# A change to a kernel

A Trainium2 kernel in raw Bass. Each change is traced through the code before it is run; then its result is given, and at the end why.

## The inputs

From the reference program:

~~~python
D_MODEL = 1024
BATCH = 1
SEQ = 512
DEPTH = 2
HEAD_DIM = 64
N_HEADS_A = 8
N_HEADS_B = 8
N_KV_HEADS_B = 2
DILATED_BRANCHES = ((128, 1), (512, 4), (2048, 16))
WINDOW_B = 128
REL_BUCKETS = 32
REL_MAX_DIST = 1024
N_REL_HEADS = N_HEADS_A + N_HEADS_B
D_ATTN_IN = (3 * N_HEADS_A + N_HEADS_B + 2 * N_KV_HEADS_B) * HEAD_DIM
D_ATTN_OUT = (N_HEADS_A + N_HEADS_B) * HEAD_DIM
RWKV_HEAD = 64
RWKV_HEADS = D_MODEL // RWKV_HEAD
DECAY_LORA = 64
AAA_LORA = 64
GATE_LORA = 128
D_FF = 4 * D_MODEL
N_ATTN_LAYERS = (DEPTH + 1) // 2
N_RWKV_LAYERS = DEPTH // 2
NORM_EPS = 1e-6
GN_EPS = 64e-5
NEG_INF = -1e30
F32 = jnp.float32
DEPTH_2 = 1
PLE_DIM = 256
S5_WIDTH = 512
S5_GROUP = 16
S5_GROUPS = S5_WIDTH // S5_GROUP
S5_STATE = 64
S5_DT_MIN = 1e-3
S5_DT_MAX = 1e-1
LRU_WIDTH = 1280
LRU_HEADS = 10
LRU_HEAD_DIM = LRU_WIDTH // LRU_HEADS
LRU_C = 8.0
CONV_WIDTH = 4
IN_COLS = 2 * S5_WIDTH + 2 * LRU_WIDTH + 2 * D_MODEL
_drawn_inputs = setup_inputs
def setup_inputs(seed=0):
    out = dict(first_inputs(seed))
    for name, value in second_inputs(seed + 1).items():
        if name != "x":
            out[name + "_2"] = value
    return out
def setup_inputs(seed=0):
    import zlib
    import numpy as np
    out = dict(_drawn_inputs(seed))
    spreads = {}
    factors = {'attn_sink': 8.0,
     'rk_gn_b': 4.613,
     'rk_w1': 5.709,
     'rk_w2': 6.013,
     's5_a_re_2': 64.0,
     's5_a_im_2': 37.576,
     's5_log_dt_2': 45.056,
     's5_b_re_2': 52.864,
     's5_b_im_2': 54.632,
     's5_c_re_2': 52.768,
     's5_c_im_2': 51.952,
     'conv_b_2': 5.697,
     'lru_b_a_2': 44.761,
     'lru_b_x_2': 8.0,
     'g_post_2': 2.849}
    for name, (base, spread) in spreads.items():
        noise = np.random.default_rng([zlib.crc32(name.encode()), seed]).standard_normal(out[name].shape)
        drawn = base * np.exp(spread * noise) if base else spread * noise
        out[name] = __import__('jax').numpy.asarray(drawn.astype(out[name].dtype))
    for name, factor in factors.items():
        out[name] = (out[name] * factor).astype(out[name].dtype)
    return out
~~~

## The kernel

This version passes the check below. Parts that the changes do not touch are left out, as marked.

~~~python
from contextlib import ExitStack
import numpy as np
import concourse.bass as bass
from concourse import mybir
P = 128
SEQ = 512
D = 1024
DT = D // P
FF = 4 * D
FT = FF // P
HEAD = 64
NORM_EPS = 1e-6
GN_EPS = 64e-5
NEG = -1e30
ARENA = 30800
UPB = 8
RING = 4
AHEAD = 2
BLOCK = UPB * P
CH = 64
# ... lines 21 to 24 left out
XT = S5W // P
# ... lines 26 to 35 left out
SINK_W = 3 * P + SEQ
# ... lines 37 to 44 left out
DENSE = [
    ("qk", 13, DT), ("v", 5, DT), ("attn_out", DT, DT),
    ("up0a", FT // 2, DT), ("down0a", DT, FT // 2), ("up0b", FT // 2, DT), ("down0b", DT, FT // 2),
    ("r", DT, DT), ("lora_w", 1, DT), ("k", DT, DT), ("lora_a", 1, DT), ("lora_g", 2, DT), ("rv", DT, DT), ("o", DT, DT),
    ("up1a", FT // 2, DT), ("down1a", DT, FT // 2), ("up1b", FT // 2, DT), ("down1b", DT, FT // 2),
    ("w_in", 2 * XT + 2 * LT + 2 * DT, DT), ("lru", 2 * LT, 1), ("glu", 2 * XT, XT), ("w_bs", DT, XT), ("w_bl", DT, LT), ("w_out", DT, DT), ("ple", DT, PLE // P), ("gate", DT, DT),
# ... lines 51 to 57 stand in the diff
    for name, n, k in DENSE:
        first_block[name], first_tile[name] = len(last_tile), tile
        units = n * k
        for b in range(-(-units // UPB)):
            last = min(units, (b + 1) * UPB) - 1
# ... lines 63 to 69 left out
FIRST_BLOCK, FIRST_TILE, LAST_TILE, SPLIT_COUNT, LEAD_COUNT = plan()
SHAPE = {name: (n, k) for name, n, k in DENSE}
NBLOCKS = len(LAST_TILE)
IN_TILES = ([("s5x", x) for x in range(XT)] + [("lrux", x) for x in range(LT)] + [("gs", x) for x in range(DT)]
# ... lines 74 to 79 stand in the diff
WIDE = 3
# ... lines 81 to 96 stand in the diff
_at = 0
for _name, _n in [("norm_g", 8 * DT), ("mu_prev", 6 * DT), ("mu_next", 6 * DT), ("k_k", DT), ("k_a", DT),
                  ("r_k", DT), ("gn_w", DT), ("gn_b", DT), ("w0", 2 * DT), ("a0", 2 * DT), ("g_pre", DT),
                  ("g_post", DT), ("a_re", ST), ("a_im", ST), ("log_dt", ST), ("s5_d", XT),
# ... lines 101 to 113 left out
def constants():
# ... lines 115 to 123 left out
    row, col = np.arange(CH)[:, None], np.arange(CH)[None, :]
# ... lines 125 to 152 left out
def program(nc, t, out):
    ctx = ExitStack()
    with ctx:
# ... lines 156 to 158 left out
        def sem(name):
            if name not in sems:
                sems[name] = ctx.enter_context(nc.semaphore(name))
            return sems[name]
        def rounded(name, buf, width, first=0, dtype=F32R):
            return nc.alloc_sbuf_tensor_at(name, [P, width], dtype, offset=nc.lookup_mloc(buf).addr + 4 * first)
# ... lines 165 to 172 left out
        sq = sb("sq", 2 * SEQ)
        spare = sb("spare", SEQ)
        small = sb("small", 64)
        der = sb("der", 6 * DT + DT + 8 * ST + 2 * LT)
        s5c = sb("s5c", ST * 2 * 32)
        arena = sb("arena", ARENA)
        ps = ctx.enter_context(nc.psum_tensor("ps", [P, 8 * SEQ], F32))
        lines_dram = nc.dram_tensor("bias_lines", [16, 2 * SEQ], F32)
        tables_dram = nc.dram_tensor("s5_tables", [ST, P, 2 * SEQ], F32)
        top = [0]
        def take(width):
            a = arena[:, top[0]:top[0] + width]
            top[0] += width
            assert top[0] <= ARENA, top[0]
            return a
        def take_rounded(name, width):
            take(width)
            return rounded(name, arena, width, top[0] - width)
# ... lines 191 to 193 left out
        def bank(b, width=SEQ):
            return ps[:, b * SEQ:b * SEQ + width]
        def out_bank(name, j):
            return bank(j if LEAD <= j < LED.get(name, 0) else (FIRST_TILE[name] + j) % 2)
        def tile(buf, i):
            return buf[:, bass.ts(i, SEQ)]
        def u_tile(i, shift=0):
            return u[:, bass.ds(i * PAD + 1 + shift, SEQ)]
        def u_lo_tile(i):
            return u_lo[:, bass.ds(i * PAD + 1, SEQ)]
        def col(name, i=0):
            return cols[:, bass.ds(COLS[name] + i, 1)]
        def const(name, i=0, width=P):
            return consts[:, CONSTS[name] + i * width:CONSTS[name] + (i + 1) * width]
        def square_tile(n, x):
# ... lines 209 to 215 stand in the diff
            return a.rearrange("p (c s) -> p c s", c=NCH)
        def columns_of_level(a, l, h):
            return a.rearrange("p (b h w) -> p b h w", h=2, w=1 << l)[:, :, h, :]
# ... lines 219 to 227 left out
        def derived(at, n=1):
            return der[:, at:at + n]
        wbuf = take(DT * SEQ)
# ... lines 231 to 235 left out
        bias = [take(SINK_W) for _ in range(4)]
# ... lines 237 to 243 left out
        attnT_lo = rounded("attnT_lo", arena, DT * SEQ, bias0 - DT * SEQ)
        attnT_hi = rounded("attnT_hi", arena, DT * SEQ, top[0] - DT * SEQ)
        s5_in = arena[:, bias0:bias0 + ST * 64]
        s5_t = [arena[:, bias0 + ST * (64 + 32 * n):bias0 + ST * (96 + 32 * n)] for n in range(2)]
# ... lines 248 to 254 stand in the diff
        top[0] = stage0
        rT = wbuf
        y_lo = rounded("y_lo", arena, DT * SEQ)
        k_mix_hi = rounded("k_mix_hi", arena, DT * SEQ, top[0])
# ... lines 259 to 270 left out
        mixes = [mix_r, kTr, mix_k, mix_r, vTr, mix_k]
        mix_parts = {0: (r_mix_hi, r_mix_lo), 2: (k_mix_hi, k_mix_lo)}
        top[0] = pair0
# ... lines 274 to 300 left out
        top[0] = stage0
        in_u_hi = rounded("in_u_hi", arena, DT * SEQ)
# ... lines 303 to 350 left out
        y_ready, y_taken = sem("y_ready"), sem("y_taken")
# ... lines 352 to 354 left out
        def _(sp):
# ... lines 356 to 399 left out
            def load_bias(i, half):
                for e in range(2):
                    head = i * 2 + e if half == 0 else i + 8 + 4 * e
                    src = bass.AP(lines_dram, head * (2 * SEQ), [[1, P], [1, SINK_W]])
# ... lines 404 to 429 left out
            sp.wait_ge(sem("sq_used"), means_before(9))
# ... lines 431 to 448 left out
        def _(pe):
# ... lines 450 to 509 left out
            def mean_square(n, x):
                pe.wait_ge(sem("sq_ready"), DT * n + x + 1)
# ... lines 512 to 526 stand in the diff
                def all_but_last(j):
                    if j == DT - 1:
                        pe.wait_ge(sem("sq_summed"), sums_before(n + 1))
# ... lines 530 to 535 stand in the diff
                        pe.wait_ge(sem("sq_summed"), sums_before(n + 1))
                        pe.wait_ge(sem("rms_ready"), n)
                        mean_columns(square_tile(n, 0), True, True)
# ... lines 539 to 541 left out
            def split_tile(n):
                def ready(x):
                    pe.wait_ge(sem("u_split"), DT * n + x + 1)
# ... lines 545 to 610 left out
            pe.wait_ge(y_taken, FIRST_TILE["attn_out"])
# ... lines 612 to 621 left out
            dense("attn_out", lambda x: (tile(attnT_hi, x), tile(attnT_lo, x)),
                  rhs_ready=lambda j, x: pe.wait_ge(sem("attn_split"), 2 * (x % 4) + x // 4 + 1) if j == 0 else None,
                  midway=summed_squares(1))
            mean_square(1, DT - 1)
            spread_root(1)
            def mlp(n, first_norm):
                def up(part, **kw):
                    dense(f"up{n}{part}", lambda x: (tile(mlp_u_hi, x), u_lo_tile(x)), **kw)
                def down(half, **kw):
                    dense(f"down{n}{'ab'[half]}", lambda x: (tile(mid_hi, x), tile(mid_lo, x)), rhs_ready=lambda j, x: (
                        pe.wait_ge(sem("mid_split"), FT * n + FT // 2 * half + x + 1) if j == 0 else None), **kw)
# ... lines 633 to 645 stand in the diff
                    pe.wait_ge(sem("kk_clamped"), x - 1)
                nc.tensor.matmul(bank(4 + x % 2), const("head_sum"), sq[:, x % 2 * SEQ:(x % 2 + 1) * SEQ],
                                 start=True, stop=True).then_inc(sem("kk_summed"), 1)
# ... lines 649 to 661 left out
            first, last = (lambda per, c=0: c), (lambda per, c=0: (DT - 1) * per + c)
# ... lines 663 to 669 left out
            for m, (name, _) in enumerate(MIXES):
                def mix_ready(x):
                    pe.wait_ge(sem("mixed"), DT * m + x + 1)
# ... lines 673 to 678 left out
                    pe.wait_ge(sem("mix_split"), DT * (m // 2) + x + 1)
# ... lines 680 to 701 left out
            def each_scored(d, F):
                for c in range(NCH):
                    for e in range(2):
                        rows, crossed, at = slice(e * HEAD, (e + 1) * HEAD), slice((1 - e) * HEAD, (2 - e) * HEAD), slice(c * CH, (c + 1) * CH)
# ... lines 706 to 710 left out
            def each_turned_al(d, F, v=None):
                for c in range(NCH):
                    for e in range(2):
                        rows, crossed, at = slice(e * HEAD, (e + 1) * HEAD), slice((1 - e) * HEAD, (2 - e) * HEAD), slice(c * CH, (c + 1) * CH)
# ... lines 715 to 720 left out
            def last_half(d, l):
                for c in range(NCH):
                    for e in range(2):
                        rows, crossed, at = slice(e * HEAD, (e + 1) * HEAD), slice((1 - e) * HEAD, (2 - e) * HEAD), slice(c * CH, (c + 1) * CH)
                        mm = nc.tensor.matmul(columns_of_level(B[d][rows, at], l, 1 - d), R[d]["TT"][rows, at],
                                              columns_of_level(R[d]["X"][rows, at], l, 1 - d), start=True, stop=True)
# ... lines 727 to 752 left out
            def pair(parity, n, prev, nxt):
# ... lines 754 to 796 left out
                            each_half(B[d], R[d]["TT"], R[d]["X"], l, 1 - d).then_inc(sem("dt_ready"), 1)
# ... lines 798 to 846 left out
                        mm = nc.tensor.matmul(O[d][rows, at], R[d]["S"][rows, at], F[d]["ro"][rows, at],
                                              start=False, stop=True, skip_group_check=True)
                    return mm
                def read_by_outputs(d):
                    for j in range(1, NCH):
                        _, at = of_step(j, d)
                        for e in range(2):
                            rows, crossed = slice(e * HEAD, (e + 1) * HEAD), slice((1 - e) * HEAD, (2 - e) * HEAD)
# ... lines 855 to 857 left out
                def step_matrices(d):
                    for j in range(1, NCH - 1):
                        _, at = of_step(j, d)
                        for e in range(2):
                            rows, crossed = slice(e * HEAD, (e + 1) * HEAD), slice((1 - e) * HEAD, (2 - e) * HEAD)
# ... lines 863 to 865 left out
                for d in range(2):
                    pe.wait_ge(sem("t_updated"), n(10, 2 * (LEVELS - 2) + d + 1))
                    pe.wait_ge(sem("inner_taken"), n(6, 3 + d))
                    for j in range(NCH):
                        c, at = of_step(j, d)
                        for e in range(2):
                            crossed = slice((1 - e) * HEAD, (2 - e) * HEAD)
# ... lines 873 to 915 left out
            out_variances(last)
            def last_outputs(x):
                pe.wait_ge(sem("y_split"), x + 1)
            dense("o", lambda x: (tile(y_hi, x), tile(y_lo, x)), lead=last_outputs, midway=summed_squares(5))
# ... lines 920 to 928 stand in the diff
                else:
                    pe.wait_ge(sem("s5_in_taken"), 4 * p)
                pe.wait_ge(y_taken, FIRST_TILE["w_in"] + max(p // 2 + 1, LED["w_in"]))
# ... lines 932 to 957 left out
            dense("w_in", lambda x: (tile(in_u_hi, x), u_lo_tile(x)), lead=split_tile(3), after=s5_slot)
# ... lines 959 to 970 left out
            dense("w_bs", lambda x: tile(s5g, x),
                  rhs_ready=lambda j, x: pe.wait_ge(y_taken, FIRST_TILE["glu"] + 2 * x + 2) if j == 0 else None)
            dense("w_bl", lambda x: tile(lrug, x),
                  rhs_ready=lambda j, x: pe.wait_ge(sem("lru_gated"), x + 1) if j == 0 else None)
            dense("w_out", lambda x: (tile(in_u_hi, x), tile(gs_lo, x)),
                  rhs_ready=lambda j, x: pe.wait_ge(sem("merged_split"), x + 1) if j == 0 else None, midway=summed_squares(9))
# ... lines 977 to 986 left out
        def _(act):
            def squares(n, x, src):
                if n % 2 == 0 and n not in FOLDED and x >= 2:
                    act.wait_ge(sem("sq_used"), means_before(n) + x - 1)
                nc.scalar.activation(square_tile(n, x), src, ACT.Square).then_inc(sem("sq_ready"), 1)
            def split_high(b, i=0, step=0):
                slot = slice(b % RING * BLOCK, (b % RING + 1) * BLOCK)
                act.wait_ge(landed[b % RING], i * (16 * step // RING) + 16 * (b // RING + 1))
# ... lines 995 to 1009 stand in the diff
                        act.wait_ge(sem("x_loaded"), 16)
                    else:
                        act.wait_ge(sem("h_ready"), (n // 2 - 1) * DT + x + 1)
                    if n in FOLDED:
                        g = col("norm_g", n * DT + x)
                        nc.scalar.activation(tile(mlp_u_hi, x), tile(h, x), ACT.Copy, scale=g).then_inc(sem("u_high"), 1)
                    squares(n, x, tile(h, x))
                if n not in FOLDED:
                    root_mean(n)
            def take_out(name, n, dst=wbuf, splits=0, splits_next=False):
                for x in range(DT):
# ... lines 1021 to 1024 left out
                    act.wait_ge(y_ready, FIRST_TILE[name] + x + 1)
                    squares(n, x, bank((FIRST_TILE[name] + x) % 2))
                    nc.scalar.activation(tile(dst, x), bank((FIRST_TILE[name] + x) % 2), ACT.Copy).then_inc(y_taken, 1)
# ... lines 1028 to 1030 left out
            def take_tile(name, x, dst, func=ACT.Copy, **kw):
                act.wait_ge(y_ready, FIRST_TILE[name] + x + 1)
                nc.scalar.activation(dst, out_bank(name, x), func, **kw).then_inc(y_taken, 1)
# ... lines 1034 to 1053 left out
            for x in range(DT):
# ... lines 1055 to 1060 left out
                nc.scalar.activation(by_block(tile(qT, x))[:, :, ::-1], by_block(bank((FIRST_TILE["qk"] + x) % 2)), ACT.Copy,
                                     scale=float(HEAD) ** -0.5).then_inc(y_taken, 1)
# ... lines 1063 to 1116 left out
            def mlp(n, first_norm):
# ... lines 1118 to 1130 left out
                for half, part in enumerate("ab"):
# ... lines 1132 to 1148 left out
                    for x in range(DT):
                        for b in range(b0 + 2 * x + AHEAD, b0 + 2 * x + 2 + AHEAD):
                            split_high(b)
                        if half == 0:
                            act.wait_ge(y_ready, t0 + x + 1)
                            nc.scalar.activation(tile(wbuf, x), bank((t0 + x) % 2), ACT.Copy).then_inc(y_taken, 1)
                            if n == 1:
                                for j in (2 * x, 2 * x + 1):
                                    turn_table(j)
# ... lines 1158 to 1173 stand in the diff
                    act.wait_ge(y_ready, FIRST_TILE["k"] + DT)
                at = MU0 + MIXES[m][1] * DT + x
                nc.scalar.activation(tile(mixes[m], x), u_tile(x), ACT.Copy, scale=der[:, at:at + 1]
                                     ).then_inc(sem("mix_started"), 1)
            def mix_high(m, x):
                act.wait_ge(sem("mixed"), m * DT + x + 1)
                nc.scalar.activation(tile(mix_parts[m][0], x), tile(mixes[m], x), ACT.Copy).then_inc(sem("mix_high"), 1)
# ... lines 1181 to 1191 stand in the diff
                for b in range(b0 + RING + early, b0 + wide + AHEAD):
                    split_high(b)
                for x in range(DT):
                    if wide <= x < DT - AHEAD:
                        split_high(b0 + x + AHEAD)
                    if after is not None and x >= DT - AHEAD:
                        split_high(FIRST_BLOCK[after] + x + AHEAD - DT)
                    take_tile(name, x, tile(dst, x))
                    if beside is not None:
                        beside(x)
            def k_mix_beside(x):
# ... lines 1203 to 1212 left out
            def kk_square(x):
                if x >= 2:
                    act.wait_ge(sem("kk_summed"), x - 1)
                nc.scalar.activation(sq[:, x % 2 * SEQ:(x % 2 + 1) * SEQ], tile(kTr, x), ACT.Square,
                                     scale=col("k_k", x)).then_inc(sem("kk_squared"), 1)
            def kk_root(x):
                act.wait_ge(sem("kk_clamped"), x + 1)
                nc.scalar.activation(tile(kk, x), tile(kk, x), ACT.Sqrt).then_inc(sem("kk_root"), 1)
# ... lines 1221 to 1234 left out
            def decays(n, F, d):
                act.wait_ge(sem("decay_scanned"), n(2, d + 1))
                nc.scalar.activation(F[d]["ka"], F[d]["ro"], ACT.Exp, scale=DECAY).then_inc(sem("decays_ready"), 1)
                act.wait_ge(sem("decays_ready"), n(4, 2 * d + 1))
                nc.scalar.activation(F[d]["ro"], F[d]["ro"], ACT.Exp, scale=-DECAY).then_inc(sem("decays_ready"), 1)
            def take_value(x):
# ... lines 1241 to 1249 stand in the diff
            take_split("k", kTr, None, lora_mixes_beside)
            mix_starts(5)
            take_tile("lora_a", 0, lo_a)
            act.wait_ge(y_taken, FIRST_TILE["lora_g"])
# ... lines 1254 to 1302 left out
            def pair(parity, n, prev, nxt):
# ... lines 1304 to 1344 left out
                for j in range(NCH - 1):
                    for d in range(2):
# ... lines 1347 to 1351 left out
                        nc.scalar.activation(R[d]["S"][:, to * CH:(to + 1) * CH], bank(4 * d + 1)[:, c * CH:(c + 1) * CH], ACT.Identity,
                                             scale=p_end[parity][d][:, c:c + 1]).then_inc(sem("state_ready"), 1)
# ... lines 1354 to 1368 left out
            out_squares(last)
            out_logs(last)
            out_inverses(last)
            y_high(last)
# ... lines 1373 to 1381 stand in the diff
                    for b in range(RING, LED["w_in"] + AHEAD):
                        split_high(FIRST_BLOCK["w_in"] + b)
                if LED["w_in"] <= n < len(IN_TILES) - AHEAD:
                    split_high(FIRST_BLOCK["w_in"] + n + AHEAD)
                act.wait_ge(y_ready, t0 + n + 1)
                src = out_bank("w_in", n)
                if name == "s5x":
                    nc.scalar.activation(tile(s5x, x), src, ACT.Copy).then_inc(y_taken, 1)
                elif name == "lrux":
                    nc.scalar.activation(lrux[:, x * LPAD + CONV - 1:(x + 1) * LPAD], src, ACT.Copy).then_inc(y_taken, 1)
                elif name in ("gs", "gl"):
                    nc.scalar.activation(tile(gs if name == "gs" else gl, x), src, ACT.Sigmoid).then_inc(y_taken, 1)
                else:
# ... lines 1395 to 1399 left out
                    nc.scalar.activation(sgt[k % 2], src, ACT.Sigmoid).then_inc(sem("silu_sigmoid"), 1)
# ... lines 1401 to 1406 left out
            act.wait_ge(sem("gelu_ready"), XT)
            for x in range(LT):
                act.wait_ge(y_ready, t0 + 2 * x + 1)
                nc.scalar.activation(rate[x], bank((t0 + 2 * x) % 2), ACT.Sigmoid, bias=col("b_a", x)).then_inc(y_taken, 1)
# ... lines 1411 to 1453 left out
            for x in range(DT):
                act.wait_ge(sem("h_ready"), 4 * DT + x + 1)
                nc.scalar.activation(tile(in_u_hi, x), tile(h, x), ACT.Copy).then_inc(sem("h_high"), 1)
# ... lines 1457 to 1459 left out
            for x in range(DT):
                act.wait_ge(y_ready, FIRST_TILE["gate"] + x + 1)
                if x >= 2:
                    act.wait_ge(sem("gated"), x - 1)
                nc.scalar.activation(sgt[x % 2], bank((FIRST_TILE["gate"] + x) % 2), ACT.Sigmoid).then_inc(y_taken, 1)
# ... lines 1465 to 1475 left out
        def _(dve):
            V_ = nc.vector
# ... lines 1478 to 1481 left out
            def link(ins):
                mark(ins)
# ... lines 1484 to 1494 stand in the diff
                dve.wait_ge(sem("rstd_ready"), n + 1)
                for x in range(DT + 2):
                    if x < DT:
                        scaled(g, x, tile(h, x), u_tile(x))
                    if split is not None and x >= 2:
                        dve.wait_ge(sem("u_high"), split * DT + x - 1)
                        V_.tensor_tensor(u_lo_tile(x - 2), u_tile(x - 2), tile(u_hi, x - 2).bitcast(F32), ALU.subtract
                                         ).then_inc(sem("u_split"), 1)
            def sum_square(n, x):
                dve.wait_ge(sem("sq_ready"), DT * n + x + 1)
                if x >= 2:
                    dve.wait_ge(sem("sq_summed"), sums_before(n) + x - 1)
                V_.tensor_tensor(square_tile(n, 0), square_tile(n, 0), square_tile(n, x), ALU.add
                                 ).then_inc(sem("sq_summed"), 1)
# ... lines 1509 to 1514 stand in the diff
                for x in range(DT + 2):
                    if x < DT:
                        scaled(g, x, tile(buf, x), tile(buf, x))
                    if 1 <= x <= DT:
                        dve.wait_ge(sem("normed"), normed_before(n) + x)
                        V_.tensor_tensor(tile(h, x - 1), tile(h, x - 1), tile(buf, x - 1), ALU.add
                                         ).then_inc(sem("h_ready"), 1)
                    if split is not None and x >= 2:
                        dve.wait_ge(sem("u_high"), split * DT + x - 1)
                        V_.scalar_tensor_tensor(out=u_lo_tile(x - 2), in0=tile(h, x - 2),
                                                scalar=col("norm_g", (n + 1) * DT + x - 2),
                                                in1=tile(mlp_u_hi, x - 2).bitcast(F32), op0=ALU.mult, op1=ALU.subtract
                                                ).then_inc(sem("u_split"), 1)
# ... lines 1528 to 1531 left out
            TT, TS, STT = V_.tensor_tensor, V_.tensor_scalar, V_.scalar_tensor_tensor
# ... lines 1533 to 1540 left out
            TS(th, th, PI_BELOW, -PI_BELOW, ALU.min, ALU.max).then_inc(sem("s5_angles"), 1)
# ... lines 1542 to 1625 left out
            def weights(n):
                r, at = n % 4, slice(SINK_AT, SINK_AT + key_width(n))
                dve.wait_ge(sem("p_ready"), n + 1)
                V_.reciprocal(small[:, 16 + r:17 + r], small[:, 8 + r:9 + r]).then_inc(sem("rden_ready"), 1)
                dve.wait_ge(sem("rden_ready"), n + 1)
                TS(p_sb[r][:, at], p_sb[r][:, at], small[:, 16 + r:17 + r], None, ALU.mult).then_inc(sem("p_scaled"), 1)
# ... lines 1632 to 1646 left out
            def phase(j):
# ... lines 1648 to 1650 left out
                iota = const("iota", 0, SEQ)
                link(TS(a, iota, der[:, PHH + j:PHH + j + 1], None, ALU.mult))
                link(TS(b, a, ROUND, -ROUND, ALU.add, ALU.add))
                link(TT(a, a, b, ALU.subtract))
# ... lines 1655 to 1661 stand in the diff
                    dve.wait_ge(sem("relu_ready"), i * 8 + (done + j + 1))
                    TT(mid[:, at], out_bank(f"up{n}{part}", j), relu[j % 2], ALU.mult).then_inc(y_taken, 1)
                def middle(part, j, i=0):
                    t0, done = FIRST_TILE[f"up{n}{part}"], n * FT + "ab".index(part) * FT // 2
                    at = bass.ds(i * (8 * SEQ) + j * SEQ, SEQ)
                    dve.wait_ge(y_taken, i * 8 + (t0 + j + 1))
                    TT(mid[:, at], mid[:, at], bank(6), ALU.mult).then_inc(sem("mid_ready"), 1)
                    dve.wait_ge(sem("mid_high"), i * 8 + (done + j + 1))
                    TT(mid_lo[:, at], mid[:, at], mid_hi[:, at].bitcast(F32), ALU.subtract).then_inc(sem("mid_split"), 1)
                for half, part in enumerate("ab"):
                    if half == 0:
                        for j in range(WIDE):
                            evacuate(part, j)
                        sum_squares(first_norm)
# ... lines 1676 to 1682 stand in the diff
                            if j == 8:
                                dve.wait_ge(sem("rstd_ready"), first_norm + 1)
                            for m in middles_beside(j):
                                middle(part, m)
                    else:
                        with dve.Fori(0, 2) as i:
                            for j in range(8):
                                evacuate(part, j, i)
                                middle(part, j, i)
                    if n == 1 and half == 0:
                        for j in range(ST):
                            phase(j)
# ... lines 1695 to 1726 stand in the diff
                    dve.wait_ge(sem("kk_summed"), n + 1)
                    TS(tile(kk, n), bank(4 + n % 2), 1e-24, None, ALU.max).then_inc(sem("kk_clamped"), 1)
                if 1 <= n <= DT:
                    dve.wait_ge(sem("kk_root"), n)
                    V_.reciprocal(tile(kk, n - 1), tile(kk, n - 1)).then_inc(sem("kk_inverse"), 1)
# ... lines 1732 to 1739 left out
            def decay_sums(n, F, d):
                r = F[d]
                dve.wait_ge(sem("z_taken"), n(6, 1 + d))
                src, dst = (r["ka"], r["ro"]) if d == 0 else (r["ka"][:, ::-1], r["ro"][:, ::-1])
# ... lines 1744 to 1749 left out
            def decayed_kk(n, F, ends_at, d):
                r = F[d]
                to, at, first = [(slice(1, CH), slice(0, CH - 1), 0), (slice(0, CH - 1), slice(1, CH), CH - 1)][d]
                al, by = chunks(r["al"]), chunks(pair_tile(kk, n))
                dve.wait_ge(sem("decays_ready"), n(4, 2 * (d + 1)))
                V_.tensor_copy(ends_at[d], ends(r["ro"], d)).then_inc(sem("p_end_ready"), 1)
# ... lines 1756 to 1818 left out
                            V_.transpose(R[d]["TT"], R[d]["T"]).then_inc(sem("t_turned"), 1)
# ... lines 1820 to 1868 left out
            first, last = (lambda per, c=0: c), (lambda per, c=0: (DT - 1) * per + c)
# ... lines 1870 to 1881 left out
            for d in range(2):
                out_with_bonus(last, final, d)
            for d in range(2):
                out_gated(last, final, d)
            out_summed(last)
# ... lines 1887 to 1894 stand in the diff
                    return lrux[:, x * LPAD + n:x * LPAD + n + SEQ]
                part = conv_sum[x % 2]
                dve.wait_ge(y_taken, t0 + XT + x + 1)
# ... lines 1898 to 1942 left out
            for k in range(XT + LT):
                dst = tile(s5g, k) if k < XT else tile(lrug, k - XT)
# ... lines 1945 to 2034 left out
                G.tensor_copy(chunks(R[d]["TT"]), eye).then_inc(sem("tt_filled"), 1)
# ... lines 2036 to 2089 left out
def lay_out(**inputs):
# ... lines 2091 to 2102 left out
    w_in = units(a["w_in_2"][0])
# ... lines 2104 to 2111 left out
        for part, at in (("a", slice(0, half)), ("b", slice(half, FF))):
# ... lines 2113 to 2161 left out
~~~

## The check

Each version is built for the chip and then run in the instruction-level simulator with its race detector on. The run must end, and the outputs must be finite and agree with the reference within bounds. A version can fail by a data race, a semaphore race, a deadlock, NaN or inf, wrong values, a read of memory that it has not written, or a refusal by the build. The simulator fills memory that was never written with NaN and refuses most reads of bytes that still belong to an earlier tile.

## Change 1, to the kernel above

~~~diff
--- before.py
+++ after.py
@@ -51,7 +51,7 @@
 ]
 SPLIT = {"qk", "v", "attn_out", "r", "k", "o", "w_in", "up0a", "down0a", "up0b", "down0b", "up1a", "down1a", "up1b", "down1b",
          "w_out", "ple", "gate"}
-LED = {"up0a": 3, "r": 3, "k": 3, "up1a": 3, "w_in": 3}
+LED = {"up0a": 3, "r": 6, "k": 3, "up1a": 3, "w_in": 4}
 def plan():
     first_block, first_tile, last_tile, split_count, lead_count = {}, {}, [], [], {}
     tile = split = 0
@@ -74,6 +74,7 @@
             + [("gl", x) for x in range(DT)] + [("s5g", x) for x in range(XT)] + [("lrug", x) for x in range(LT)])
 IN_COLUMN = {"s5x": 0, "s5g": XT, "lrux": 2 * XT, "lrug": 2 * XT + LT, "gs": 2 * XT + 2 * LT, "gl": 2 * XT + 2 * LT + DT}
 FOLDED = (2, 6)
+JOINED = (3, 7)
 MIXES = [("r", 0), ("lora_w", 1), ("k", 2), ("lora_a", 4), ("lora_g", 5), ("rv", 3)]
 NORM_STEPS = 6
 LEAD = 2
@@ -81,16 +82,20 @@
 def normed_before(n):
     return DT * (n - sum(f < n for f in FOLDED))
 def means_before(n):
-    return sum(1 if f in FOLDED else 2 if f % 2 else DT for f in range(n))
+    return sum(1 if f in FOLDED else 6 if f in JOINED else 0 if f - 1 in JOINED else 2 if f % 2 else DT for f in range(n))
+def crossed_sum(x):
+    return 4 * x - 2 if x else 1
+def added_sums(x):
+    return 4 * x + 1
 def summed(n):
-    return DT - 1 if n in FOLDED else DT - 2 if n % 2 else 0
+    return DT - 1 if n in FOLDED else crossed_sum(DT - 1) + 1 if n in JOINED else DT - 2 if n % 2 else 0
 def sums_before(n):
     return sum(summed(f) for f in range(n))
 BLOCKS = SEQ // P
 GATED = 2 * DT + XT + LT
 S5_PAIRS = ST // 2
 def s5_in_after(p):
-    return XT - 1 + 3 * p
+    return max(XT - 1 + 3 * p, LED["w_in"])
 def s5_out_after(p):
     return XT + 4 + 3 * p
 COLS = {}
@@ -209,7 +214,19 @@
             if n in FOLDED:
                 return tile(wbuf, x)
             return u_tile(x) if n % 2 else sq[:, x % 2 * SEQ:(x % 2 + 1) * SEQ]
-        root, root_inverse = small[:, 48:48 + BLOCKS], small[:, 52:52 + BLOCKS]
+        def root(n):
+            at = 32 if n in JOINED else 57 if n - 1 in JOINED else 48
+            return small[:, at:at + BLOCKS]
+        def root_inverse(n):
+            at = 44 if n - 1 in JOINED else 52
+            return small[:, at:at + BLOCKS]
+        joined_square = small[:, 12:12 + BLOCKS]
+        def spread_bank(n):
+            return bank(7 if n - 1 in JOINED else 6)
+        def joined_tile(c, x):
+            return (u_tile(x), sq[:, min(x, 1) * SEQ:(min(x, 1) + 1) * SEQ], tile(by_gain, x))[c]
+        def joined_mean(c):
+            return bank(5)[:, (c - 1) * BLOCKS:c * BLOCKS] if c else bank(7)[:, 0:BLOCKS]
         def of_head(a, e):
             return a[e * HEAD:(e + 1) * HEAD, :]
         def chunks(a):
@@ -248,7 +265,8 @@
         tmp0 = bias0 + ST * 128
         top[0] = stage0
         mid, mid_lo, mid_hi = take_parts("mid", FT // 2 * SEQ)
-        mlp_u_hi = take_rounded("mlp_u_hi", DT * SEQ)
+        by_gain = take(DT * SEQ)
+        mlp_u_hi = rounded("mlp_u_hi", arena, DT * SEQ, top[0] - DT * SEQ)
         relu = [take(SEQ) for _ in range(2)]
         turn_a, turn_b = [take(SEQ) for _ in range(2)], [take(SEQ) for _ in range(2)]
         turn_cs = [take(2 * SEQ) for _ in range(2)]
@@ -512,15 +530,15 @@
                 if x == 0 and n:
                     pe.wait_ge(sem("rms_ready"), n)
                 mean_columns(square_tile(n, x), x == 0, x == DT - 1)
-            def mean_columns(squares, first, last):
+            def mean_columns(squares, first, last, out=bank(7)):
                 for b in range(BLOCKS):
-                    mm = nc.tensor.matmul(bank(7)[:, b:b + 1], squares[:, b * P:(b + 1) * P], const("mean", 0, 1),
+                    mm = nc.tensor.matmul(out[:, b:b + 1], squares[:, b * P:(b + 1) * P], const("mean", 0, 1),
                                           start=first and b == 0, stop=last and b == BLOCKS - 1)
                 mm.then_inc(sem("sq_used"), 1)
             def spread_root(n):
                 pe.wait_ge(sem("root_inverted"), n + 1)
                 for b in range(BLOCKS):
-                    mm = nc.tensor.matmul(bank(6)[:, b * P:(b + 1) * P], root_inverse[:, b:b + 1].to_broadcast([P, P]),
+                    mm = nc.tensor.matmul(spread_bank(n)[:, b * P:(b + 1) * P], root_inverse(n)[:, b:b + 1].to_broadcast([P, P]),
                                           const("ident"), start=True, stop=True)
                 mm.then_inc(sem("rstd_ready"), 1)
             def summed_squares(n):
@@ -530,6 +548,23 @@
                         pe.wait_ge(sem("rms_ready"), n)
                         mean_columns(square_tile(n, 0), True, False)
                 return all_but_last
+            def joined_sums(n):
+                def all_but_last(j):
+                    if j == DT - 1:
+                        pe.wait_ge(sem("sq_summed"), sums_before(n) + added_sums(DT - 2))
+                        pe.wait_ge(sem("rms_ready"), n)
+                        for c in range(3):
+                            mean_columns(joined_tile(c, 0), c < 2, False, joined_mean(c))
+                return all_but_last
+            def joined_roots(n):
+                pe.wait_ge(sem("sq_ready"), DT * n + 2 * DT - 1)
+                mean_columns(joined_tile(0, DT - 1), False, True, joined_mean(0))
+                pe.wait_ge(sem("sq_summed"), sums_before(n) + crossed_sum(DT - 1))
+                mean_columns(joined_tile(1, DT - 1), False, False, joined_mean(1))
+                pe.wait_ge(sem("sq_ready"), DT * n + 2 * DT)
+                mean_columns(joined_tile(2, DT - 1), False, True, joined_mean(2))
+                spread_root(n)
+                spread_root(n + 1)
             def folded_root(n):
                 def between(j):
                     if j == WIDE + 3:
@@ -633,13 +668,9 @@
                 up("a", lead=split_tile(n + 1), midway=folded_root(first_norm))
                 down(0, steps=4)
                 up("b", steps=2)
-                down(1, midway=summed_squares(first_norm + 1))
-                mean_square(first_norm + 1, DT - 1)
-                spread_root(first_norm + 1)
+                down(1, midway=joined_sums(first_norm + 1))
+                joined_roots(first_norm + 1)
             mlp(0, 2)
-            for x in range(DT):
-                mean_square(4, x)
-            spread_root(4)
             def head_norm(x):
                 pe.wait_ge(sem("kk_squared"), x + 1)
                 if x >= 2:
@@ -920,9 +951,6 @@
             mean_square(5, DT - 1)
             spread_root(5)
             mlp(1, 6)
-            for x in range(DT):
-                mean_square(8, x)
-            spread_root(8)
             def s5_in(p):
                 if p == 0:
                     pe.wait_ge(sem("s5b_landed"), 16)
@@ -995,15 +1023,21 @@
                 nc.scalar.activation(ring_hi[:, slot], ring[:, slot], ACT.Copy).then_inc(sem("weights_high"), 1)
             def split_u_high(n, u_hi):
                 for x in range(DT):
-                    act.wait_ge(sem("normed"), normed_before(n) + x + 1)
+                    if n - 1 in JOINED:
+                        act.wait_ge(sem("normed"), normed_before(n - 1) + min(2 * x + 3, 2 * DT))
+                    else:
+                        act.wait_ge(sem("normed"), normed_before(n) + x + 1)
                     nc.scalar.activation(tile(u_hi, x), u_tile(x), ACT.Copy).then_inc(sem("u_high"), 1)
             def load_root():
                 nc.scalar.activation(small[:, 56:57], const("eps", 3, 1), ACT.Sqrt)
             def root_mean(n):
-                act.wait_ge(sem("sq_used"), means_before(n + 1))
+                act.wait_ge(sem("sq_used"), means_before(n) + 4 if n in JOINED else means_before(n + 1))
                 if n:
                     act.wait_ge(sem("root_inverted"), n)
-                nc.scalar.activation(root, bank(7)[:, 0:BLOCKS], ACT.Sqrt, bias=const("eps", 0, 1)).then_inc(sem("rms_ready"), 1)
+                nc.scalar.activation(root(n), bank(7)[:, 0:BLOCKS], ACT.Sqrt, bias=const("eps", 0, 1)).then_inc(sem("rms_ready"), 1)
+            def joined_root(n):
+                act.wait_ge(sem("sq_summed"), sums_before(n))
+                nc.scalar.activation(root(n), joined_square, ACT.Sqrt).then_inc(sem("rms_ready"), 1)
             def pre_norm(n):
                 for x in range(DT):
                     if n == 0:
@@ -1158,16 +1192,19 @@
                         else:
                             act.wait_ge(y_taken, t0 + x + 1)
                             squares(first_norm + 1, x, tile(wbuf, x))
+                            g = col("norm_g", (first_norm + 1) * DT + x)
+                            nc.scalar.activation(joined_tile(2, x), tile(wbuf, x), ACT.Square, scale=g).then_inc(sem("sq_ready"), 1)
                             if x == DT - 2:
                                 load_root()
                 root_mean(first_norm + 1)
+                joined_root(first_norm + 2)
             mlp(0, 2)
             split_high(FIRST_BLOCK["r"] + AHEAD)
-            pre_norm(4)
+            split_high(FIRST_BLOCK["r"] + AHEAD + 1)
             act.wait_ge(sem("mu_ready"), 1)
             def mix_start(m, x):
                 if m == 0:
-                    act.wait_ge(sem("normed"), normed_before(4) + x + 1)
+                    act.wait_ge(sem("normed"), normed_before(3) + 2 * x + 2)
                 if x == 0 and m in (3, 4):
                     act.wait_ge(y_ready, FIRST_TILE["r"] + DT)
                 if x == 0 and m == 5:
@@ -1181,11 +1218,11 @@
             def mix_starts(m):
                 for x in range(DT):
                     mix_start(m, x)
-                    if m == 0 and x >= 2:
-                        mix_high(m, x - 2)
-                if m == 0:
-                    mix_high(m, DT - 2)
-                    mix_high(m, DT - 1)
+                    if m == 0:
+                        mix_high(m, x)
+                        b = RING + x - DT // 2
+                        if RING <= b < LED["r"]:
+                            split_high(FIRST_BLOCK["r"] + b)
             def take_split(name, dst, after, beside=None, early=0):
                 b0 = FIRST_BLOCK[name]
                 wide = LED[name]
@@ -1241,9 +1278,8 @@
                 take_tile("rv", x, tile(vTr, x))
             first, last = (lambda per, c=0: c), (lambda per, c=0: (DT - 1) * per + c)
             mix_starts(0)
-            split_high(FIRST_BLOCK["r"] + AHEAD + 1)
             mix_starts(1)
-            take_split("r", rT, "k", k_mix_beside)
+            take_split("r", rT, "k", k_mix_beside, max(LED["r"] - RING, 0))
             split_high(FIRST_BLOCK["k"] + AHEAD)
             take_tile("lora_w", 0, lo_w, ACT.Tanh)
             split_high(FIRST_BLOCK["k"] + AHEAD + 1)
@@ -1373,9 +1409,8 @@
             take_out("o", 5, kTr, splits=AHEAD)
             mlp(1, 6)
             split_high(FIRST_BLOCK["w_in"] + AHEAD)
-            pre_norm(8)
+            split_high(FIRST_BLOCK["w_in"] + AHEAD + 1)
             split_u_high(8, in_u_hi)
-            split_high(FIRST_BLOCK["w_in"] + AHEAD + 1)
             t0 = FIRST_TILE["w_in"]
             for n, (name, x) in enumerate(IN_TILES):
                 if n == 0:
@@ -1484,11 +1519,11 @@
                 dve.wait_ge(sem("param_step"), steps[0])
             def inverse_root(n):
                 dve.wait_ge(sem("rms_ready"), n + 1)
-                if n:
+                if n and n - 1 not in JOINED:
                     dve.wait_ge(sem("rstd_ready"), n)
-                V_.reciprocal(root_inverse, root).then_inc(sem("root_inverted"), 1)
-            def scaled(g, x, src, dst):
-                V_.scalar_tensor_tensor(out=dst, in0=src, scalar=col(g[0], g[1] + x), in1=bank(6),
+                V_.reciprocal(root_inverse(n), root(n)).then_inc(sem("root_inverted"), 1)
+            def scaled(g, x, src, dst, by=bank(6)):
+                V_.scalar_tensor_tensor(out=dst, in0=src, scalar=col(g[0], g[1] + x), in1=by,
                                         op0=ALU.mult, op1=ALU.mult).then_inc(sem("normed"), 1)
             def pre_norm(n, g, split=None, u_hi=None):
                 inverse_root(n)
@@ -1509,6 +1544,40 @@
             def sum_squares(n):
                 for x in range(1, summed(n) + 1):
                     sum_square(n, x)
+            def crossed(n, x):
+                dve.wait_ge(y_taken, FIRST_TILE["down0b" if n == 3 else "down1b"] + x + 1)
+                if x >= 2:
+                    dve.wait_ge(sem("sq_summed"), sums_before(n) + added_sums(x - 1))
+                V_.scalar_tensor_tensor(out=joined_tile(1, x), in0=tile(wbuf, x), scalar=col("norm_g", n * DT + x), in1=tile(h, x),
+                                        op0=ALU.mult, op1=ALU.mult).then_inc(sem("sq_summed"), 1)
+            def joined_added(n, x):
+                dve.wait_ge(sem("sq_ready"), DT * n + 2 * x + 2)
+                dve.wait_ge(sem("sq_summed"), sums_before(n) + crossed_sum(x))
+                for c in range(3):
+                    V_.tensor_tensor(joined_tile(c, 0), joined_tile(c, 0), joined_tile(c, x), ALU.add
+                                     ).then_inc(sem("sq_summed"), 1)
+            def joined_inverses(n):
+                inverse_root(n)
+                dve.wait_ge(sem("sq_used"), means_before(n + 1))
+                dve.wait_ge(sem("root_inverted"), n + 1)
+                s, by = joined_square, root_inverse(n)
+                link(V_.tensor_tensor(s, joined_mean(2), by, ALU.mult))
+                link(V_.scalar_tensor_tensor(out=s, in0=joined_mean(1), scalar=2.0, in1=s, op0=ALU.mult, op1=ALU.add))
+                link(V_.tensor_tensor(s, s, by, ALU.mult))
+                link(V_.tensor_tensor(s, s, root(n - 1), ALU.add))
+                V_.tensor_scalar(s, s, NORM_EPS, None, ALU.max).then_inc(sem("sq_summed"), 1)
+                inverse_root(n + 1)
+                dve.wait_ge(sem("rstd_ready"), n + 1)
+            def branch_scaled(n, x):
+                scaled(("norm_g", n * DT), x, tile(wbuf, x), tile(wbuf, x))
+            def branch_added(n, x, normed):
+                dve.wait_ge(sem("normed"), normed_before(n) + normed)
+                V_.tensor_tensor(tile(h, x), tile(h, x), tile(wbuf, x), ALU.add).then_inc(sem("h_ready"), 1)
+            def next_scaled(n, g, x):
+                if x == 0:
+                    dve.wait_ge(sem("rstd_ready"), n + 2)
+                dve.wait_ge(sem("h_ready"), n // 2 * DT + x + 1)
+                scaled(g, x, tile(h, x), u_tile(x), spread_bank(n + 1))
             def post_norm(n, g, buf=wbuf, split=None):
                 inverse_root(n)
                 dve.wait_ge(sem("rstd_ready"), n + 1)
@@ -1655,7 +1724,7 @@
                 link(STT(out=a, in0=iota, scalar=der[:, PHL + j:PHL + j + 1], in1=a, op0=ALU.mult, op1=ALU.add))
                 link(TS(b, a, ROUND, -ROUND, ALU.add, ALU.add))
                 TT(a, a, b, ALU.subtract).then_inc(sem("s5_phase"), 1)
-            def mlp(n, first_norm, g):
+            def mlp(n, first_norm):
                 def evacuate(part, j, i=0):
                     t0, done = FIRST_TILE[f"up{n}{part}"], n * FT + "ab".index(part) * FT // 2
                     at = bass.ds(i * (8 * SEQ) + j * SEQ, SEQ)
@@ -1676,7 +1745,7 @@
                         for j in range(WIDE, WIDE + 3):
                             evacuate(part, j)
                         dve.wait_ge(sem("sq_used"), means_before(first_norm + 1))
-                        TS(root, bank(7)[:, 0:BLOCKS], NORM_EPS, None, ALU.add).then_inc(sem("rms_ready"), 1)
+                        TS(root(first_norm), bank(7)[:, 0:BLOCKS], NORM_EPS, None, ALU.add).then_inc(sem("rms_ready"), 1)
                         inverse_root(first_norm)
                         for j in range(WIDE + 3, FT // 2):
                             evacuate(part, j)
@@ -1695,32 +1764,47 @@
                 t0 = FIRST_TILE[f"down{n}b"]
                 for x in range(DT):
                     if x >= 2:
-                        sum_square(first_norm + 1, x - 1)
+                        joined_added(first_norm + 1, x - 1)
                     dve.wait_ge(y_ready, t0 + x + 1)
                     TT(tile(wbuf, x), tile(wbuf, x), bank((t0 + x) % 2), ALU.add).then_inc(y_taken, 1)
-                post_norm(first_norm + 1, ("norm_g", (g + 1) * DT))
-            mlp(0, 2, 2)
-            inverse_root(4)
-            dve.wait_ge(sem("rstd_ready"), 5)
+                    crossed(first_norm + 1, x)
+                joined_inverses(first_norm + 1)
+            mlp(0, 2)
             dve.wait_ge(sem("pads_zeroed"), 2)
             def mix_low(m, x):
                 dve.wait_ge(sem("mix_high"), DT * (m // 2) + x + 1)
                 high, low = mix_parts[m]
                 TT(tile(low, x), tile(mixes[m], x), tile(high, x).bitcast(F32), ALU.subtract).then_inc(sem("mix_split"), 1)
+            def mix_back(m, c, x):
+                dve.wait_ge(sem("mix_started"), m * DT + x + 1)
+                STT(out=tile(mixes[m], x), in0=u_tile(x, -1), scalar=col("mu_prev", c * DT + x),
+                    in1=tile(mixes[m], x), op0=ALU.mult, op1=ALU.add).then_inc(sem("mix_half"), 1)
+            def mix_ahead(m, c, x):
+                dve.wait_ge(sem("mix_half"), m * DT + x + 1)
+                STT(out=tile(mixes[m], x), in0=u_tile(x, 1), scalar=col("mu_next", c * DT + x),
+                    in1=tile(mixes[m], x), op0=ALU.mult, op1=ALU.add).then_inc(sem("mixed"), 1)
+            for y in range(DT + 2):
+                if y < DT:
+                    branch_scaled(3, y)
+                if y >= 2:
+                    mix_low(0, y - 2)
+                if 1 <= y <= DT:
+                    mix_back(0, 0, y - 1)
+                if y < DT:
+                    branch_added(3, y, 2 * y + 1)
+                if 1 <= y <= DT:
+                    mix_ahead(0, 0, y - 1)
+                if y < DT:
+                    next_scaled(3, ("norm_g", 4 * DT), y)
             for m, (_, c) in enumerate(MIXES):
-                for y in range(DT + 1 + (m == 0) + 2 * (m in (0, 2))):
-                    x = y - (m == 0)
-                    if m == 0 and y < DT:
-                        scaled(("norm_g", 4 * DT), y, tile(h, y), u_tile(y))
-                    if 0 <= x < DT:
-                        dve.wait_ge(sem("mix_started"), m * DT + x + 1)
-                        STT(out=tile(mixes[m], x), in0=u_tile(x, -1), scalar=col("mu_prev", c * DT + x),
-                            in1=tile(mixes[m], x), op0=ALU.mult, op1=ALU.add).then_inc(sem("mix_half"), 1)
+                if m == 0:
+                    continue
+                for x in range(DT + 1 + 2 * (m == 2)):
+                    if x < DT:
+                        mix_back(m, c, x)
                     if 1 <= x <= DT:
-                        dve.wait_ge(sem("mix_half"), m * DT + x)
-                        STT(out=tile(mixes[m], x - 1), in0=u_tile(x - 1, 1), scalar=col("mu_next", c * DT + x - 1),
-                            in1=tile(mixes[m], x - 1), op0=ALU.mult, op1=ALU.add).then_inc(sem("mixed"), 1)
-                    if m in (0, 2) and x >= 3:
+                        mix_ahead(m, c, x - 1)
+                    if m == 2 and x >= 3:
                         mix_low(m, x - 3)
             for n in range(DT + 2):
                 if n < DT:
@@ -1887,8 +1971,19 @@
             y_low(last)
             sum_squares(5)
             post_norm(5, ("norm_g", 5 * DT), kTr, split=2)
-            mlp(1, 6, 6)
-            pre_norm(8, ("g_pre", 0), 3, in_u_hi)
+            mlp(1, 6)
+            branch_scaled(7, 0)
+            for y in range(DT + 1):
+                if y < DT:
+                    branch_added(7, y, max(2 * y, 1))
+                if y + 1 < DT:
+                    branch_scaled(7, y + 1)
+                if y < DT:
+                    next_scaled(7, ("g_pre", 0), y)
+                if y >= 1:
+                    dve.wait_ge(sem("u_high"), 3 * DT + y)
+                    TT(u_lo_tile(y - 1), u_tile(y - 1), tile(in_u_hi, y - 1).bitcast(F32), ALU.subtract
+                       ).then_inc(sem("u_split"), 1)
             t0 = FIRST_TILE["w_in"]
             def convolve(x):
                 def tap(n):
~~~

### Trace

1. Hunks in order.
- `LED`: r 3→6, w_in 3→4. `JOINED = (3, 7)`.
- `means_before`, `summed`, `s5_in_after`: new counts for sq_used, sq_summed and the S5 slots.
- `root`, `root_inverse`, `joined_square`: columns of `small`. `spread_bank`: banks 6 and 7. `joined_tile`: u, sq, by_gain. `joined_mean`: banks 7 and 5.
- `by_gain` shares mlp_u_hi's bytes.
- PE: `joined_sums` and `joined_roots` replace the sums of norms 3, 4, 7, 8.
- ACT: a second Square per tile, `joined_root`, moved `split_high` calls, new `normed` counts.
- DVE: `crossed`, `joined_added`, `joined_inverses`, then merged loops for norms 3+4 and 7+8.

2. Is the algebra right? The new h is h + r·g·w, so its mean square is mean(h²) + 2r·mean(g·w·h) + r²·mean((g·w)²). DVE forms m2·r, then 2·m1 + s, then s·r, then adds `root(n - 1)`. `root(2)` holds `bank(7) + NORM_EPS`, written by the folded norm from squares of h before the MLP, so eps is already inside and `joined_root` correctly takes Sqrt without a bias. Values agree.

3. Does `sq_summed` count out for n=3? DVE order: crossed(0)=1, crossed(1)=2, added(1)=5, crossed(2)=6, added(2)=9, crossed(3)=10, ..., added(6)=25, crossed(7)=26, final max=27. The formulas give `crossed_sum(7)`=26, `added_sums(6)`=25, `summed(3)`=27. They match.

4. `sq_used`: `joined_sums` gives 3 and `joined_roots` gives 3, so 6. `means_before(3)` = 8+2+1 = 11. ACT waits 15, reached by the last bank-7 sum; DVE waits 17, all six. `sq_ready`: norms 0..2 give 24, norm 3 gives two per tile up to 40, which equals the old 8 for norm 3 plus 8 for norm 4. PE's 39 is the Square of tile 7 into u, and 40 is by_gain's tile 7.

5. Can two sums share bank 5? For c=1, `start` is true at b=0 only; that clears the bank's written-bits, as the Trainium skill's PSUM page says. Columns 1..3 and then c=2's columns 4..7, all with start false, find clear bits and overwrite. Neither group starts again, so the later partials add. The last matmul there carries stop, and DVE reads only after count 17, when PE is idle on bank 5. One PSUM input per DVE instruction is used. Legal.

6. Slots in `sq`: crossed(0) uses half 0 and every later one half 1. crossed(x) waits added(x-1) before rewriting half 1. PE reads half 0 after 25 while crossed(7) writes half 1, and reads half 1 after 26. No overlap. u_tile(0), by_gain tile 0 and sq half 0 are final after added(6).

7. by_gain over mlp_u_hi: its last PE readers are the up-b matmuls, which precede down-b on PE; ACT writes tile x after `y_taken` t0+x+1, which follows a down-b tile. Ordered, since PE matmuls complete in program order. Whether some left-out load lands there before `joined_roots` cannot be seen.

8. Roots. Columns: root(3) 32..35, root(4) 57..60, root(2) 48..51, inverses 52..55 and 44..47, squares 12..15, probe column 56. These are disjoint and inside 64. inverse_root(3) waits rms_ready 4 and rstd_ready 3. inverse_root(4) skips the rstd wait, but writes 44..47, which spread 3 does not read. The linked chain waits `param_step` between steps, and `root_inverted` ≥ n+1 is awaited before `by` is read. ACT's `joined_root` waits 27. No cycle: PE's spread 3 needs root_inverted 4, spread 4 needs 5.

9. Bank 7: ACT reads the mean, then PE spreads norm 4 there after root_inverted 5, which follows ACT's read through rms_ready. The next mean writer waits for norm 5's sums, after DVE's `next_scaled`.

10. Merged loop for 3+4, normed base 16: y=0 gives branch 1, next 2; y=1 gives 3, 4; y=7 gives 15, 16. `branch_added` waits 2y+1 and `mix_start` 2x+2; both fit. `next_scaled` waits h_ready 8+x+1. At y, mix_low(y-2) needs mix_high(y-2), which needs mixed(y-2) from pass y-1; mix_back(y-1) needs mix_start(y-1), which needs next_scaled(y-1) from pass y-1. No cycle; mix_low(7) comes at y=9.

11. Does mix_r or its parts alias wbuf, which is still being read? rT is wbuf and is filled while r's parts are still contracted, and mix_r is reused at m=3 with rT live, so neither can share it. rT tile 0 itself is written after all mixes, hence after branch_added(7).

12. Loop for 7+8, base 40: branch(0)=1, branch(1)=2, next(0)=3, branch(2)=4, next(1)=5, ..., next(7)=16. `branch_added` waits max(2y,1), correct; ACT waits min(2x+3,16), correct. in_u_hi is placed at the arena's start, apparently over wbuf; ACT writes tile x after next_scaled(x), which waited on h_ready for tile x, so the last read of wbuf tile x is over.

13. LED r=6 with RING 4. Banks used are 0..5; bank 5's means are read before the lead, and head_norm's later use follows ACT's takes. Blocks: 0,1 in the MLP tail, 2,3 before the mixes, 4,5 at x=4,5, then 6,7 by `early`=2, then k's 0,1. All eight occur once, in order. Could ACT hang at x=4 waiting for block 4 to land, with mix 5..7 still unissued? If a block held one whole output tile, block 0 would stay busy until x=7 and this would be a cycle. If the lead's units are laid x-major, block 0 covers x=0,1 and is freed early; block 4 is first needed at x=5. The dense routine, `plan`'s lead counts and the packing are left out. The existing `early` parameter and `LEAD_COUNT` are consistent with the second layout, but the printed lines do not prove it.

14. w_in with LED 4: blocks 2,3 precede the split, n=0 does 4,5, and n=4 does 6. `s5_in_after(0)`=4 is at or past the lead, and s5_in waits y_taken of at least LED, so bank 3 is emptied. Remaining pairs 6, 9, ... are unchanged.

15. Removed waits: norm 4/8 `pre_norm` on ACT waited h_ready and fed sq; those reads are gone, and later users use recounted values (`means_before(9)`=26 includes 0 for norms 4 and 8). Nothing printed depends on the removed ones.

16. Weighing: no printed count or alias fails. The riskiest accesses are the six-wide lead over four slots (a hang if blocks were tile-major) and by_gain's longer life. The new PSUM reads of bank 5 are closed by `dve.wait_ge(sem("sq_used"), means_before(n + 1))`. The forecast is a pass, with deadlock as the main remaining chance.

Verdict before the run: it passes the check (chance of passing: 75 in 100).

### Result

The version passed the check. It also gave the right result on a Trainium2 chip.

## Why change 1 passed

A near version failed with a data race:

~~~text
RaceCondition: Single-core race (core 0)
READ(arena) without proper synchronization with prior op WRITE(k_mix_lo_62) which is DVE instruction #649, but this READ is only synchronized with DVE instructions through #646.
Prior Instruction I-20223 : DVE TensorTensor wait:S[mix_high]>=16 out=[dt.float32r@k_mix_lo_62_set+3584:[[4096, 128], [1, 512]]] in=[dt.float32@arena_set+26880:[[30800, 128], [1, 512]], dt.float32@k_mix_hi_58_set+3584:[[4096, 128], [1, 512]]] op=AluOpType.subtract  update:S[mix_split]++1
[cut]
~~~

From that version to this one:

~~~diff
--- before.py
+++ after.py
@@ -1807,6 +1807,4 @@
                     if m == 2 and x >= 3:
                         mix_low(m, x - 3)
-                if m == 2:
-                    mix_low(m, DT - 1)
             for n in range(DT + 2):
                 if n < DT:
~~~

The easy slip is in the DVE tail for `k`. With `m == 2` the loop is `range(DT + 1 + 2 * (m == 2))`, so x runs 0 to 10, and `if m == 2 and x >= 3:` calls `mix_low(2, 0)` to `mix_low(2, 7)`. That is eight calls, one write of each `k_mix_lo` tile, and `mix_split` goes from 8 to 16. PE waits `DT * (m // 2) + x + 1`, which is 16 for tile 7, so a single write meets that wait.

The near version added `mix_low(m, DT - 1)` after the loop: a second write of tile 7. The message fits: the output offset 3584 is 7 × 512, the wait is `mix_high` >= 16, and the write is DVE #649, while the reader is synchronized only through #646. The message does not name the reading instruction: it says `READ(arena)`, not a read of `k_mix_lo`, so the reader is another use of the same bytes through the arena, likely the added call's own read of `tile(mixes[m], x)`, which the printed instruction shows as an `arena` input.

The rule, from the message: a read must be synchronized with the write of the bytes it takes. Here the loop bound alone supplies the last tile, and each tile is written once before its count.

The trace in hindsight. The pass was reached by checking the counts of the joined norms (steps 3, 4, 10 and 12), but step 10 ran only the merged `m == 0` loop. The `m == 2` loop, where the near version broke, was never counted.

False words:
- Step 8, "ACT's `joined_root` waits 27": `sums_before(4)` is 0 + 6 + 7 + 27 = 40; 27 is norm 3's share.
- Step 11, "after all mixes": `rT` tile 0 needs only the `m == 0` mixes; `mix_starts(5)` is issued after `take_split("r", ...)`. The order against `branch_added(3, 7)` still holds.

Step 13 rested on the left-out dense routine and `plan` packing, step 7 on left-out loads, and step 11's alias argument on left-out placements. The simulator pass settles that no hang or race arises there in this version; the chip gave the right result.

To carry over. When a software-pipelined loop is rewritten, run each stage's index to the last trip and count that every tile is written exactly once, because a repeated tail call can write after the reader's wait is already met.
